# A change to a kernel

A Trainium2 kernel in raw Bass. Each change is traced through the code before it is run; then its result is given, and at the end why.

## The inputs

From the reference program:

~~~python
D_MODEL = 2048
BATCH = 1
SEQ = 256
DEPTH = 1
HEAD_DIM = 64
Q_BLOCK = 128
RMS_EPS = 1e-6
MASK_VALUE = -1e30
ALIBI_MAX_EXP = 8.0
FOX_HEADS = 7
NSA_HEADS = 8
NSA_KV_GROUPS = 2
NSA_CMP_LEN = 32
NSA_CMP_STRIDE = 16
NSA_SEL_BLOCK = 64
NSA_TOP_N = 16
NSA_WINDOW = 512
NSA_FORCE_SCORE = 1e4
DIL_CONFIGS = ((128, 1), (512, 4), (2048, 16))
DIL_HEADS_PER_GROUP = 3
DIL_HEADS = DIL_HEADS_PER_GROUP * len(DIL_CONFIGS)
DIFF_HEADS = 4
DIFF_QK_DIM = 64
DIFF_V_DIM = 2 * DIFF_QK_DIM
MIX_WIDTH = (FOX_HEADS + NSA_HEADS + DIL_HEADS) * HEAD_DIM + DIFF_HEADS * DIFF_V_DIM
D_FF = ((8 * D_MODEL + 3 * 256 - 1) // (3 * 256)) * 256
NSA_KV = NSA_KV_GROUPS * HEAD_DIM
N_IN = sum(w for _, w in IN_SPLITS)
CHUNK = 64
N_MEM = 256
NORM_EPS = 1e-6
NEG_INF = -1e30
A_HEADS = 8
A_HEAD_DIM = 128
A_WIDTH = A_HEADS * A_HEAD_DIM
A_LEFT_CHUNKS = 8
A_BAND = (A_LEFT_CHUNKS + 1) * CHUNK
REL_CLIP = 128
B_HEADS = 16
B_HEAD_DIM = 64
B_WIDTH = B_HEADS * B_HEAD_DIM
DECAY_LORA = 64
def setup_inputs(seed=0):
    out = dict(first_inputs(seed))
    for name, value in second_inputs(seed + 1).items():
        if name != "x":
            out[name + "_2"] = value
    return out
def setup_inputs(seed=0):
    import zlib
    import numpy as np
    out = dict(_drawn_inputs(seed))
    spreads = {}
    factors = {'norm_mix_g': 8.0,
     'norm_ffn_g': 7.757,
     'fox_f_bias': 3.138,
     'nsa_cmp_pos': 6.67,
     'diff_lambda': 3.861,
     'diff_subln_g': 8.0,
     'a_q_g_2': 8.0,
     'a_k_g_2': 8.0,
     'b_mu_w_2': 64.0,
     'b_k_k_2': 64.0,
     'b_k_a_2': 11.862,
     'b_ln_b_2': 22.434,
     'mem_norm_g_2': 8.0,
     'c_q_g_2': 8.0,
     'c_k_g_2': 8.0,
     'a_rel_bias_2': 8.0,
     'b_w2_2': 5.679,
     'b_ln_w_2': 4.788}
    for name, (base, spread) in spreads.items():
        noise = np.random.default_rng([zlib.crc32(name.encode()), seed]).standard_normal(out[name].shape)
        drawn = base * np.exp(spread * noise) if base else spread * noise
        out[name] = jnp.asarray(drawn.astype(out[name].dtype))
    for name, factor in factors.items():
        out[name] = (out[name] * factor).astype(out[name].dtype)
    return out
~~~

## The kernel

This version passes the check below. Parts that the changes do not touch are left out, as marked.

~~~python
import concourse.bass as bass
from concourse import mybir
from contextlib import ExitStack
import numpy as np
P = 128
SEQ = 256
TT = SEQ // P
D = 2048
KT = D // P
DH = 64
FOX, NSA, DIL, DIFF = 7, 8, 9, 4
N_CMP = 15
CMP_LEN, CMP_STRIDE = 32, 16
D_FF = 5632
KF = D_FF // P
CH = 512
LOAD = KT * CH
# ... lines 18 to 25 left out
N_ADA, N_EARLY, N_MID = 24, 8, 12
PLAN = {}
# ... lines 28 to 32 left out
        PLAN[name] = (at, n)
# ... lines 34 to 43 left out
N_CONST = place(CONST, ("ident", 128), ("ones", 128), ("tri", 128), ("valid", 2))
# ... lines 45 to 58 left out
GROUP_SEQ = [(0, 1), (0, 0), (1, 1), (1, 0), (0, 4), (0, 2), (0, 3), (1, 2), (1, 3), (0, 5), (0, 6), (1, 5), (1, 6), (1, 4)]
NSA_FIRST = (4, 2)
UNIT_ORDER = [(qt, p) for qt, g in GROUP_SEQ for p in GROUPS[g]]
N_ATT = len(UNIT_ORDER)
UNIT = LOAD // 4
N_BLOCK1 = PLAN["c_q"][0]
RING = 4
FILL = PLAN["a_qk"][0]
N_FILL, N_PRE, PRE_MM = 30, 160, 12
F_AV, F_B, F_Z, F_ZB, F_G = 4, 6, 12, 16, 18
W_IN_USED = 288
W_IN_ORDER = (7, 8, 0, 1, 4, 5, 2, 9, 10, 11, 3, 6)
# ... lines 71 to 76 stand in the diff
             for i in range(PLAN[name][1]) for q in range(per or (4, 4, 3)[i % 3])])
UNIT_AT = {at: g for g, at in enumerate(STREAM)}
END1 = len(STREAM)
N_C_Q = 4 * PLAN["c_q"][1]
LORA = END1 + N_C_Q
UPS_ORDER = (0, 2, 1)
def source_of(g):
    if g < END1:
        return STREAM[g]
    load, q = divmod(g - END1 - (g > LORA), 4)
    load += N_BLOCK1
    i = load - PLAN["ups"][0]
    if 0 <= i < 6:
        load = PLAN["ups"][0] + 2 * UPS_ORDER[i // 2] + i % 2
    return load, q
def unit_of(load, q=0):
    if load >= N_BLOCK1:
        g = END1 + 4 * (load - N_BLOCK1) + q
        return g + (g >= LORA)
    return UNIT_AT[load, q]
# ... lines 97 to 102 left out
FILL_BANKS = (0, 1, 6)
def plan_fill():
# ... lines 105 to 121 left out
    low = {at: [] for at in order}
# ... lines 123 to 125 left out
        first, first_low = (at_mm[v, 0], at_mm[v, 8]) if v < end else (len(order) - 1, len(order) - 1)
        for half in range(2):
# ... lines 128 to 130 left out
    for load in range(FILL, FILL + N_FILL):
        last = unit_of(load, 3)
# ... lines 133 to 137 left out
HOSTED = 4 * N_DENSE
HOSTED_LOADS = W_IN_ORDER[N_DENSE:]
HOSTED_UNITS = [(i, q, 4) for i in range(4) for q in range(4)] + [(4 + nb, q, 2) for nb in range(4) for q in range(2)]
LAST_HOSTED = HOSTED + len(HOSTED_UNITS)
N_STEPS = N_ATT + 4
STEP_MM = [12] * 32 + [9] * 16 + [8] * 3 + [24]
def plan_hosted():
# ... lines 145 to 157 left out
    assert u == LAST_HOSTED, u
    high = [[] for _ in range(N_STEPS)]
    low = [[] for _ in range(N_STEPS)]
    for v in range(HOSTED + 2, LAST_HOSTED + 2):
        n = at_mm[v - 2, PER_UNIT - 1]
        first, first_low = (at_mm[v, 0], at_mm[v, 8]) if v < LAST_HOSTED else (N_STEPS - 1, N_STEPS - 1)
        for half in range(2):
            high[min(n + half, first)].append((v, half))
            low[min(n + 1 + half, first_low)].append((v, half))
# ... lines 167 to 169 left out
            for m in range(TT):
                evict[min(at_mm[HOSTED + k, 12 * m + 11] + m, N_STEPS - 1)].append((i, m, HOSTED + k))
# ... lines 172 to 178 stand in the diff
ADA_READ_SLOT = {min(k + 4, 27): N_EARLY + m for m, k in enumerate(ADA_END[:-1])}
MID_SUM = {n + 2: N_EARLY + i // 8 for n, i in MID_PIECE.items() if i % 8 == 7}
# ... lines 181 to 249 left out
    def __init__(self, engine, semaphore, start=0):
        self.engine, self.semaphore, self.n = engine, semaphore, start
# ... lines 252 to 255 left out
    def wait(self):
        self.engine.wait_ge(self.semaphore, self.n)
def hybrid_blocks(nc, A, out):
    ctx = ExitStack()
    with ctx:
# ... lines 261 to 269 left out
        xn = sb("xn", TT, D)
        arena = sb("arena", 22000)
        cst = sb("cst", N_CONST)
        misc = sb("misc", 870)
        psum = ctx.enter_context(nc.psum_tensor("psum", [P, 8, CH], F32))
        ACC, TRB, OB = 0, 4, 6
# ... lines 276 to 312 left out
        g_row = arena[:, 14336:14336 + D]
        xT_flat = xT[:].rearrange("p k s -> p (k s)")
        g_row2, diag2 = xT_flat[:, 2048:4096], xT_flat[:, 0:2048].rearrange("p (k n) -> p k n", n=P)
        g_tmp2 = xn[:].rearrange("p m n -> p (m n)")[:, 0:1024].rearrange("p (m n) -> p m n", m=TT)
# ... lines 317 to 320 left out
        FFN_U, DOWN_U = unit_of(PLAN["ffn"][0]), unit_of(PLAN["down"][0])
# ... lines 322 to 325 left out
        h_lo_b = parts("h_low_b", at_byte["xn"] + 4 * 3072, KF - LO_A, SEQ)
        def h_low(k):
            return h_lo_a[:, k:k + 4] if k < LO_A else h_lo_b[:, k - LO_A:k - LO_A + 4]
        xn_flat = xn[:].rearrange("p m n -> p (m n)")
        silu_g, gu = xn_flat[:, 0:1024], xn_flat[:, 1024:2048].rearrange("p (m n) -> p m n", m=TT)
# ... lines 331 to 337 stand in the diff
            else:
                at = xn_flat[:, 2048:3072]
# ... lines 340 to 358 left out
        squares = fac[:, :, 0:8].rearrange("p m (a n) -> p m a n", a=2)
# ... lines 360 to 373 left out
        fd_part = [arena[:, at:at + 1024].rearrange("p (m n) -> p m n", m=TT) for at in (0, 1024, 4096, 5120)]
# ... lines 375 to 392 left out
        s_ = S
# ... lines 394 to 396 left out
        small0 = small(2)
        GROUP_END = [UNIT_ORDER.index((qt, GROUPS[g][-1])) for qt, g in GROUP_SEQ]
        DIL_AT = [GROUP_END[GROUP_SEQ.index((qt, 0))] for qt in range(TT)]
        DIFF_AT = [GROUP_END[GROUP_SEQ.index((qt, 6))] + 5 for qt in range(TT)]
# ... lines 401 to 471 left out
        ring = Wb[:, 0].rearrange("p (r n) -> p r n", r=RING)
        wb_byte = at_byte["xT"] - 4 * 2 * LOAD
        ring_lo = parts("unit_low", wb_byte, RING, UNIT)
        unit_hi = parts("unit_high", wb_byte + 4 * RING * UNIT, 2, UNIT)
        z_lo = parts("z_low", wb_byte + 4 * (RING + 2) * UNIT, KT, SEQ)
# ... lines 477 to 481 left out
        z_hi = parts("z_high", at_byte["xT"], KT, SEQ)
# ... lines 483 to 497 left out
        def pool_block2(pool):
            def repeated(dst, name, i=0, n=W3):
                return pool.dma_start(dst, A[name][i:i + 1, 0:n].broadcast_to([P, n]))
            pool.wait_ge(s_["unit_done"], DOWN_U)
# ... lines 502 to 508 stand in the diff
            pool.dma_start(vec[:, 176:176 + 512], A["vec2"][:, 0:512]).then_inc(s_["gain_in"], 16)
# ... lines 510 to 573 left out
            pool.dma_start(HF, x1_dram).then_inc(s_["x1_back"], 16)
        def act_block2(act, copy, final_squares, rounds, high, split_transposes, woven):
# ... lines 576 to 581 stand in the diff
            def read_c_q(i):
                act.wait_ge(s_["unit_done"], unit_of(PLAN["c_q"][0] + i, 3) + 1)
                copy(c_q[:, :, i * CH:(i + 1) * CH], psum[:, 2 * (i % 2):2 * (i % 2) + 2]).then_inc(s_["acc_free"], 1)
            def head_roots(n):
                act.wait_ge(s_["hroot_in"], n + 1)
                A_(hs_a, hs_a, ACT.Sqrt).then_inc(s_["hroot"], 1)
            def unit_exps(n, qt, t, from_psum):
                act.wait_ge(s_["scored"], n + 1)
                if n - U0 >= 2 and from_psum:
                    act.wait_ge(s_["pt_sum"], n - 1)
                for j in range(2):
                    nk = SEQ if from_psum else P * (qt + 1)
                    src = psum[:, SB + n % 2, j * SEQ:(j + 1) * SEQ] if from_psum else prob2[:, n % 2, j, 0:nk]
                    A_(prob2[:, n % 2, j, 0:nk], src, ACT.Exp, bias=nmax[:, qt, 2 * t + j:2 * t + j + 1],
                       accum_out=sums[:, qt, 2 * t + j:2 * t + j + 1]).then_inc(s_["exps"], 1)
# ... lines 597 to 602 left out
            def read_round(r, dst, factor=1.0):
                bank = TRB + rounds[0] % 2
# ... lines 605 to 617 left out
            act.wait_ge(s_["unit_done"], LORA + 1)
            copy(lora, psum[:, OB, 0:SEQ]).then_inc(s_["lora_raw"], 1)
            high(FILL_AHEAD[1])
            def half_high(g, half):
                if half == 0:
                    act.wait_ge(UNIT_IN[g % RING], 16 * (g // RING + 1))
                    act.wait_ge(s_["unit_done"], g - 1)
                c = slice(half * UNIT // 2, (half + 1) * UNIT // 2)
                copy(unit_hi[:, g % 2, c], ring[:, g % RING, c]).then_inc(s_["unit_high" if half else "unit_half"], 1)
# ... lines 627 to 715 left out
            def y_round(hi):
                bank = TRB + rounds[0] % 2
# ... lines 718 to 775 left out
        def pe_block2(pe, mm, transposes, unit, split_product, woven, first_load, rounds):
# ... lines 777 to 1027 left out
            base, acc = PLAN["ups"][0], FIRST_ACC["ups"]
            pe.wait_ge(s_["qt"], 8)
            pe.wait_ge(s_["fill_free"], 2 * N_FILL - 1)
            def up(s, q):
                hi, lo = yT[s // 4]
                if q == 0:
                    pe.wait_ge(s_["acc_free"], acc + s + 1)
# ... lines 1035 to 1056 left out
            pe.wait_ge(s_["acc_free"], FIRST_ACC["w_o"] + 1)
            w_o = unit_of(PLAN["w_o"][0])
            for q in range(4):
                pe.wait_ge(s_["tr_free"], rounds[0] - (4, 4, 2, 0)[q] if q else rounds[0] - 2)
                first_load(w_o + q, q)
# ... lines 1062 to 1070 stand in the diff
            step(V.tensor_scalar(root_bias, square_sum[:, :, 0], EPS / D, EPS * EPS, ALU.mult, ALU.add)); step.wait()
            V.scalar_tensor_tensor(roots[:, 0], square_sum[:, :, 1], 1.0 / D, root_bias, ALU.mult, ALU.add)\
# ... lines 1073 to 1077 left out
            scale_columns(h, roots[:, 0])
            def lows(name, first=0, count=None):
                base, n = PLAN[name]
                for load in range(base + first, base + (n if count is None else first + count)):
                    for q in range(4):
                        low(unit_of(load, q))
            for q in range(4):
# ... lines 1085 to 1090 stand in the diff
                w = W3 // heads
                step.wait()
# ... lines 1093 to 1098 left out
            def norm_scale(x, heads, n):
# ... lines 1100 to 1103 left out
                for m in range(TT):
                    step(V.tensor_tensor(th[:, m], xh[:, m], hs_r[:, m, 0:heads].unsqueeze(2).broadcast_to([P, heads, w]),
# ... lines 1106 to 1129 left out
            def finish(n, qt, t, w, y):
# ... lines 1131 to 1133 left out
                V.tensor_tensor(y[:, qt, 2 * t * w:(2 * t + 2) * w].rearrange("p (j d) -> p j d", j=2),
                                psum[:, OBS[n % 2], 0:2 * w].rearrange("p (j d) -> p j d", j=2),
                                f.unsqueeze(2).broadcast_to([P, 2, w]), ALU.mult).then_inc(s_["pv_read"], 1)
            def c_score(n, qt, t):
                dve.wait_ge(s_["scores"], n + 1)
                V.tensor_reduce(nmax[:, qt, 2 * t:2 * t + 2], psum[:, SB + n % 2].rearrange("p (j k) -> p j k", j=2), AX, ALU.max,
                                negate=True).then_inc(s_["scored"], 1)
# ... lines 1141 to 1187 left out
            acc = FIRST_ACC["c_q"]
# ... lines 1189 to 1323 left out
            def y_round(hi, lo):
                bank = TRB + z_rounds[0] % 2
# ... lines 1326 to 1329 left out
            for t in range(8):
# ... lines 1331 to 1391 left out
                for h2 in range(2):
                    hc = slice(t * P + h2 * DH, t * P + (h2 + 1) * DH)
                    bank = 2 + h2
# ... lines 1395 to 1445 left out
            ups, acc = unit_of(PLAN["ups"][0]), FIRST_ACC["ups"]
# ... lines 1447 to 1470 left out
                    V.tensor_tensor(xn[:, :, c], src, g, ALU.mult).then_inc(s_["acc_free"], 1)
# ... lines 1472 to 1474 left out
                    V.tensor_tensor(g, src, g, ALU.mult).then_inc(s_["acc_free"], 1)
# ... lines 1476 to 1484 left out
            acc = FIRST_ACC["w_o"]
# ... lines 1486 to 1493 left out
                    V.tensor_copy(small0[:, 0:1], cst[:, 0:1]).then_inc(s_["acc_free"], 1)
# ... lines 1495 to 1502 left out
        FIRST_ACC = {}
# ... lines 1504 to 1509 left out
        def _(sp):
# ... lines 1511 to 1520 left out
            for g in range(N_UNITS):
                if g < RING:
                    sp.wait_ge(s_["mem_done"], 16 - RING + g + 1)
                else:
                    sp.wait_ge(s_["unit_done"], g - RING + 1)
# ... lines 1526 to 1530 left out
                sp.dma_start(ring[:, g % RING], src).then_inc(UNIT_IN[g % RING], 16)
# ... lines 1532 to 1538 left out
        def _(pool):
# ... lines 1540 to 1557 left out
            pool.wait_ge(s_["acc_free"], FIRST_ACC["mem"] + 4 + 2)
            pool.dma_start(mem_dram, arena[:, 8192:8192 + TT * D]).then_inc(s_["mem_saved"], 16)
            pool.wait_ge(s_["tr_ready"], 16)
            for i in range(3, N_PIECES):
# ... lines 1562 to 1567 left out
                if i == 74:
                    pool.wait_ge(s_["piece_used"], 72)
# ... lines 1570 to 1576 stand in the diff
                else:
                    pool.wait_ge(s_["piece_used"], i - 2)
# ... lines 1579 to 1583 left out
        def _(act):
# ... lines 1585 to 1588 left out
            def square_sums(src, n):
                for m in range(TT):
                    nc.scalar.activation(xn[:, m], src[:, m], ACT.Square, accum_out=stat[:, m:m + 1])\
                      .then_inc(s_["stat_ready"], 1)
                act.wait_ge(s_["root_ready"], 2 * n + 1)
                nc.scalar.activation(rstd[:], stat[:], ACT.Sqrt).then_inc(s_["root_ready"], 1)
            def read_transposes(n_tiles, scale=None, bias=None, dst=None, factor=1.0):
                dst = xT if dst is None else dst
                for r in range(n_tiles // 2):
                    bank = TRB + rounds[0] % 2
# ... lines 1599 to 1611 left out
            def high(g):
                act.wait_ge(UNIT_IN[g % RING], 16 * (g // RING + 1))
                if g >= 2:
                    act.wait_ge(s_["unit_done"], g - 1)
                copy(unit_hi[:, g % 2], ring[:, g % RING]).then_inc(s_["unit_high"], 1)
            def split_transposes(n_tiles, dst, scale=None, bias=None, first=0):
                for r in range(first // 2, (first + n_tiles) // 2):
                    bank = TRB + rounds[0] % 2
# ... lines 1620 to 1634 left out
            def woven(g, dst, scale=None, bias=None):
                split_transposes(KT // 2, dst, scale, bias)
                for q in range(2, 4):
                    split_transposes(KT // 4, dst, scale, bias, first=q * 4)
                    high(g + q)
            def square_part(src, out_, a, nb):
                for m in range(TT):
# ... lines 1642 to 1652 stand in the diff
                act.wait_ge(s_["hg_ready"], nb + 1)
                square_part(g_tmp2, g_tmp2, 1, nb)
            act.wait_ge(s_["const_in"], 16)
            for i in range(2):
                copy(small0[:, i:i + 1], cst[:, 0:1]).then_inc(s_["acc_free"], 1)
# ... lines 1658 to 1665 left out
            def read_mem(i):
                act.wait_ge(s_["mem_done"], 4 * i + 4)
                copy(mem_out[:, :, i * CH:(i + 1) * CH], psum[:, 2 * (i % 2):2 * (i % 2) + 2])\
                    .then_inc(s_["acc_free"], 1)
# ... lines 1670 to 1674 left out
            base, acc = PLAN["w_in"][0], FIRST_ACC["w_in"]
# ... lines 1676 to 1684 left out
            def projected(pos):
                i = W_IN_ORDER[pos]
                act.wait_ge(s_["unit_done"], 4 * pos + 4)
                src = psum[:, 2 * (pos % 2):2 * (pos % 2) + 2]
                if i < 8:
                    copy(qk[:, 4 * i:4 * i + 4], src.rearrange("p b (c s) -> p (b c) s", s=SEQ),
                         scale=DH ** -0.5 if i < 4 else 1.0).then_inc(s_["acc_free"], 1)
# ... lines 1692 to 1694 left out
                copy(tm[:, :, (i - 8) * CH:(i - 7) * CH], src).then_inc(s_["acc_free"], 1)
            for pos in range(N_DENSE):
                for q in range(4):
# ... lines 1698 to 1701 left out
                    if (pos, q) == (2, 3):
                        act.wait_ge(s_["acc_free"], acc + 4)
# ... lines 1704 to 1730 left out
            def exps(n):
                qt, p = UNIT_ORDER[n]
                nk = keys(n)
                act.wait_ge(s_["scored"], n + 1)
                for j in range(2):
                    nc.scalar.activation(prob[:, n % 2, j, 0:nk], prob[:, n % 2, j, 0:nk], ACT.Exp,
                                         bias=nmax[:, qt, 2 * p + j:2 * p + j + 1],
                                         accum_out=sums[:, qt, 2 * p + j:2 * p + j + 1]).then_inc(s_["exps"], 1)
# ... lines 1739 to 1747 left out
            def diff_root(qt):
                act.wait_ge(s_["diff_in"], 2 * qt + 1)
                nc.scalar.activation(diff_ss[:, qt], diff_ss[:, qt], ACT.Sqrt).then_inc(s_["diff_in"], 1)
            def hosted_high(g, half):
                if half == 0:
                    act.wait_ge(UNIT_IN[g % RING], 16 * (g // RING + 1))
                    act.wait_ge(s_["unit_done"], g - 1)
                c = slice(half * UNIT // 2, (half + 1) * UNIT // 2)
                copy(unit_hi[:, g % 2, c], ring[:, g % RING, c]).then_inc(s_["unit_high" if half else "hosted_half"], 1)
            def hosted_read(i, m, g):
                if m == 0:
                    act.wait_ge(s_["hosted_done"], i + 1)
                else:
                    act.wait_ge(s_["unit_done"], g + 1)
# ... lines 1762 to 1768 stand in the diff
                    copy(tm[:, m, (load - 8) * CH:(load - 8) * CH + w], src[:, 0:w]).then_inc(s_["hosted_free"], 1)
                else:
                    copy(qk[:, 4 * load + 2 * m:4 * load + 2 * m + 2], src.rearrange("p (c s) -> p c s", s=SEQ),
                         scale=DH ** -0.5 if load < 4 else 1.0).then_inc(s_["hosted_free"], 1)
            def bank_round(r, bank):
                rounds[0] += 1
                act.wait_ge(s_["tr_ready"], rounds[0])
                copy(z_hi[:, 2 * r:2 * r + 2], psum[:, bank].rearrange("p (k s) -> p k s", k=2)).then_inc(s_["z_split"], 1)
            for n in range(N_STEPS):
                if 2 <= n < N_ATT + 2:
# ... lines 1779 to 1781 left out
                if n < N_ATT:
# ... lines 1783 to 1791 left out
                if n in FD_ROUNDS:
                    act.wait_ge(s_["unit_done"], unit_of(PLAN["w_in"][0] + HOSTED_LOADS[-1], FD_ROUNDS.index(n) // 2) + 1)
# ... lines 1794 to 1799 left out
            def read_g_row(n):
                act.wait_ge(s_["g_sum"], n + 1)
                copy(g_row2 if n else g_row, psum[:, 4:8].rearrange("p b n -> p (b n)")).then_inc(s_["g_row_ready"], 1)
# ... lines 1803 to 1811 left out
            nc.scalar.activation(rstd[:], stat[:], ACT.Sqrt).then_inc(s_["root_ready"], 1)
            act.wait_ge(s_["mod_ready"], 22)
            woven(FFN_U, z_hi, scale_col, mod[:, 48:64])
            acc = FIRST_ACC["ffn"]
            for v in range(END1 - FFN_U):
                i, u = divmod(v, 8)
                if i < 11 and u == 6:
                    act.wait_ge(s_["unit_done"], FFN_U + 8 * i + 4)
# ... lines 1820 to 1833 left out
        def _(pe):
            rounds = [0]
            def transposes(src, n_tiles, first=0):
                for r in range(first // 2, (first + n_tiles) // 2):
                    bank = TRB + rounds[0] % 2
# ... lines 1839 to 1848 left out
            def unit(g, k0, bank, first, last, x_hi_, x_lo_, width=CH):
                whi = unit_hi[:, g % 2].rearrange("p (k n) -> p k n", n=CH)
                wlo = ring_lo[:, g % RING].rearrange("p (k n) -> p k n", n=CH)
                pe.wait_ge(s_["unit_high"], g + 1)
                for i in range(PER_UNIT):
                    part, m, k = i // 8, i // 4 % 2, i % 4
                    w, x = ((whi, x_hi_), (whi, x_lo_), (wlo, x_hi_))[part]
                    if i == 16:
                        pe.wait_ge(s_["unit_low"], g + 1)
                    xk = x[(k0 + k) // 2][:, (k0 + k) % 2] if isinstance(x, list) else x[:, k0 + k]
                    ins = mm(psum[:, bank + m, 0:width], xk[:, m * P:(m + 1) * P], w[:, k, 0:width],
                             start=(first and i % 8 in (0, 4) and part == 0), stop=(last and part == 2 and k == 3),
                             skip_group_check=True)
                ins.then_inc(s_["unit_done"], 1)
# ... lines 1863 to 1894 left out
            def ada_sum(i):
                if i < N_EARLY:
                    pe.wait_ge(s_["early_used"], 2 * i + 2)
                    if i:
                        pe.wait_ge(s_["mod_ready"], i + (i > 8))
                else:
                    pe.wait_ge(s_["piece_used"], 8 * (i - N_EARLY + 1))
                    pe.wait_ge(s_["mod_ready"], i + 1 + (i >= N_EARLY + N_MID))
                for j in range(4):
                    ins = nc.tensor.matmul(psum[:, ada_bank(i), 508 + j:509 + j] if ada_bank(i) == SB else psum[:, ada_bank(i), j:j + 1],
                                           ada_buf(i)[:, j * P:(j + 1) * P], ones[:, 0:1], start=True, stop=True)
                ins.then_inc(s_["ada_sum"], 1)
# ... lines 1907 to 1945 left out
            base, acc = PLAN["w_in"][0], FIRST_ACC["w_in"]
            pe.wait_ge(s_["acc_free"], acc + 1)
            woven(xn, lambda c: None, 0, lambda g, q: unit_features(g, 4 * q, 0, q == 0, q == 3), made=1)
            for pos in range(1, N_DENSE):
                pe.wait_ge(s_["acc_free"], acc + pos + 1)
                for q in range(4):
# ... lines 1952 to 1960 left out
                    if (pos, q) == (4, 1):
                        pe.wait_ge(s_["logf_ready"], 1)
                        row = psum[0:FOX, TRB]
# ... lines 1964 to 1979 left out
            def scores(n):
# ... lines 1981 to 2001 left out
                for j in range(2):
                    f = 2 * t + j
                    if kind == "fd" and f < FOX:
                        bank = psum[:, SB + j, 0:nk]
# ... lines 2006 to 2051 left out
            def hosted(n):
                for g, a, b in HOSTED_PE[n]:
# ... lines 2054 to 2058 left out
                    if a == 0:
                        pe.wait_ge(s_["unit_high"], g + 1)
                    for u in range(a, b):
                        m, part, k = u // 12, u // 4 % 3, u % 4
                        w, x = ((whi, z_hi), (whi, z_lo), (wlo, z_hi))[part]
                        if u == 8:
                            pe.wait_ge(s_["unit_low"], g + 1)
                        j = 2 * i + m
                        if q == 0 and u in (0, 12):
# ... lines 2068 to 2073 left out
                            else:
                                pe.wait_ge(s_["acc_free"], acc + N_DENSE + 1)
                        bank = psum[:, FILL_BANKS[j % 3]]
                        first, last = q == 0 and u in (0, 12), q == of - 1 and u in (11, 23)
# ... lines 2078 to 2087 left out
                    if b == PER_UNIT:
                        ins.then_inc(s_["unit_done"], 1)
            def bank_round(r, bank):
# ... lines 2091 to 2093 left out
                for j in range(2):
                    for m in range(TT):
                        k = 2 * r + j
                        ins = nc.tensor.transpose(psum[:, bank, (2 * j + m) * P:(2 * j + m + 1) * P],
                                                  o[:, m, k * P:(k + 1) * P], ident)
                ins.then_inc(s_["tr_ready"], 1)
            for n in range(N_STEPS):
                hosted(n)
                if n < N_ATT:
                    scores(n)
                if 2 <= n < N_ATT + 2:
                    transpose_probs(n - 2)
                if 3 <= n < N_ATT + 3:
                    values(n - 3)
                if n in FD_ROUNDS:
# ... lines 2109 to 2117 stand in the diff
                    pe.wait_ge(s_["pv_read"], len(GROUP_SEQ) - 1)
                    transposes(o, KT // 4, 12)
            def g_rows(n):
# ... lines 2121 to 2123 left out
                    ins = nc.tensor.matmul(psum[:, 4 + b], ones, of[:, 4 * b:4 * b + 4].rearrange("p k n -> p (k n)"),
                                           start=True, stop=True)
# ... lines 2126 to 2132 stand in the diff
            w_out_unit(0, True, False)
            pe.wait_ge(s_["o_ready"], 3)
# ... lines 2135 to 2137 left out
            pe.wait_ge(s_["tr_free"], rounds[0])
            w_out_unit(2, False, True)
# ... lines 2140 to 2147 stand in the diff
                i, u = divmod(v, 8)
                g = FFN_U + v
                if i < 11:
                    if u % 4 == 0:
                        pe.wait_ge(s_["acc_free"], acc + 2 * i + u // 4 + 1)
                    if v == 0:
                        pe.wait_ge(s_["g_row_ready"], 1)
                        woven(xn, lambda c: pe.wait_ge(s_["norm_ready"], 4 + 2 * c + 2), g, first_load)
                    elif v >= 4:
                        unit(g, 4 * (u % 4), 2 * (u // 4), u % 4 == 0, u % 4 == 3, z_hi, z_lo)
                    if v in ADA_SUM_AT:
                        ada_sum(ADA_SUM_AT[v])
                else:
                    nb, k = divmod(g - DOWN_U, DOWN_K)
                    if k == 0:
                        pe.wait_ge(s_["acc_free"], FIRST_ACC["down"] + nb + 1)
# ... lines 2164 to 2168 left out
                if 1 <= i <= 11 and u == 2:
                    pe.wait_ge(s_["acc_free"], acc + 2 * i + 2)
# ... lines 2171 to 2173 left out
        def _(dve):
            step = Steps(dve, s_["dve_step"])
            V = nc.vector
            def rms(n, width=D):
                dve.wait_ge(s_["stat_ready"], 2 * n + 2)
# ... lines 2179 to 2183 left out
            def scale_columns(src, by):
# ... lines 2185 to 2193 left out
            z_rounds = [0]
            def split_transposes(n_tiles, hi, lo, scale=None, first=0):
                for r in range(first // 2, (first + n_tiles) // 2):
                    bank = TRB + z_rounds[0] % 2
# ... lines 2198 to 2208 left out
            def split_affine(bias, first):
                for r in range(first // 2, first // 2 + 2):
                    bank = TRB + z_rounds[0] % 2
# ... lines 2212 to 2221 left out
            def low(g):
                dve.wait_ge(s_["unit_high"], g + 1)
                V.tensor_tensor(ring_lo[:, g % RING], ring[:, g % RING], unit_hi[:, g % 2].bitcast(F32), ALU.subtract)\
                    .then_inc(s_["unit_low"], 1)
# ... lines 2226 to 2269 left out
            def ada_read(i):
                dve.wait_ge(s_["ada_sum"], i + 1)
                a = VEC["ada_b"][0]
                V.tensor_tensor(mod[:, 4 * i:4 * i + 4], psum[:, SB, 508:512] if ada_bank(i) == SB else psum[:, ada_bank(i), 0:4], vec[:, a + 4 * i:a + 4 * i + 4],
                                ALU.add).then_inc(s_["mod_ready"], 1)
# ... lines 2275 to 2305 left out
            acc = FIRST_ACC["w_in"]
# ... lines 2307 to 2403 left out
            def finish(G):
# ... lines 2405 to 2427 left out
                if g <= 4:
# ... lines 2429 to 2434 left out
                    tmp = items(ada_tmp if add else o[:, qt, 1024:1536], DH)
                    V.tensor_tensor(tmp, items(bank_of(G), DH), f.unsqueeze(2).broadcast_to([P, 8, DH]), ALU.mult)\
                        .then_inc(s_["pv_read"], 1)
                    if add:
                        dve.wait_ge(s_["pv_read"], G + 1)
                        step(V.tensor_tensor(dst, dst, tmp, ALU.add)); step.wait()
# ... lines 2441 to 2443 left out
                tmp = ada_tmp.rearrange("p (h a d) -> p h a d", h=2, a=2)
                V.tensor_tensor(items(ada_tmp, 2 * DH), items(bank_of(G), 2 * DH),
                                f.unsqueeze(2).broadcast_to([P, 4, 2 * DH]), ALU.mult).then_inc(s_["pv_read"], 1)
# ... lines 2447 to 2449 left out
                step(V.tensor_tensor(dst, tmp[:, :, 0], tmp[:, :, 1], ALU.add)); step.wait()
# ... lines 2451 to 2458 left out
            def diff_scale(qt):
                od = o[:, qt, 1536:2048].rearrange("p (h d) -> p h d", h=DIFF)
                dve.wait_ge(s_["diff_in"], 2 * qt + 2)
                step(V.reciprocal(diff_ss[:, qt], diff_ss[:, qt])); step.wait()
                dve.wait_ge(s_["subln_ready"], 1)
                for f in range(DIFF):
                    ins = V.scalar_tensor_tensor(od[:, f], od[:, f], diff_ss[:, qt, f:f + 1], v_("subln"), ALU.mult, ALU.mult)
                    if f < DIFF - 1 or qt == 0:
                        step(ins)
                step.wait()
                if qt:
                    ins.then_inc(s_["o_ready"], 1)
            def hosted_low(g, half):
                dve.wait_ge(s_["unit_high"] if half else s_["hosted_half"], g + 1 if half else g - (HOSTED + 2) + 1)
                c = slice(half * UNIT // 2, (half + 1) * UNIT // 2)
                ins = V.tensor_tensor(ring_lo[:, g % RING, c], ring[:, g % RING, c], unit_hi[:, g % 2, c].bitcast(F32),
                                      ALU.subtract)
                if half:
                    ins.then_inc(s_["unit_low"], 1)
            def bank_round(r, bank):
                z_rounds[0] += 1
                dve.wait_ge(s_["z_split"], z_rounds[0])
                V.tensor_tensor(z_lo[:, 2 * r:2 * r + 2], psum[:, bank].rearrange("p (k s) -> p k s", k=2),
                                z_hi[:, 2 * r:2 * r + 2].bitcast(F32), ALU.subtract).then_inc(s_["tr_free"], 1)
            def o_made():
                step.wait()
                V.tensor_copy(small0[:, 0:1], cst[:, 0:1]).then_inc(s_["o_ready"], 1)
# ... lines 2486 to 2498 stand in the diff
                    finish(G)
# ... lines 2500 to 2503 left out
                if n in FD_ROUNDS:
                    bank_round(FD_ROUNDS.index(n), FILL_BANKS[2])
                if n == N_ATT + 2:
# ... lines 2507 to 2514 stand in the diff
            V.scalar_tensor_tensor(scale_col[:], mod[:, 64:80], 1.0, v_("norm_ffn"), ALU.add, ALU.mult)\
                .then_inc(s_["mod_ready"], 1)
            def g_diag(n, col):
# ... lines 2518 to 2552 stand in the diff
            dve.wait_ge(s_["root_ready"], 6)
            step(V.reciprocal(rstd[:], rstd[:])); step.wait()
            scale_columns(h, rstd)
            def down_residual(nb):
                dve.wait_ge(s_["g_row_ready"], 2)
# ... lines 2558 to 2564 stand in the diff
                    .then_inc(s_["hg_ready"], 1)
            for q in range(4):
# ... lines 2567 to 2572 stand in the diff
                if v >= 4:
                    low(FFN_U + v)
                if 1 <= i <= 11 and u == 1:
                    dve.wait_ge(s_["unit_done"], FFN_U + 8 * i)
                    dve.wait_ge(s_["acc_free"], acc + 2 * i + 1)
                    dve.wait_ge(s_["tr_ready"], R_FFN + 2 * (i - 1))
                    V.tensor_tensor(gu, silu_g.rearrange("p (m n) -> p m n", m=TT), psum[:, 2:4], ALU.mult)\
                        .then_inc(s_["acc_free"], 1)
                if 1 <= i <= 11 and u == 5:
                    split_transposes(4, h_hi[:, 4 * (i - 1):4 * i], h_low(4 * (i - 1)))
                if v in PIECE_AT:
                    ada_pieces(PIECE_AT[v])
                if v in ADA_READ_AT:
                    ada_read(ADA_READ_AT[v])
                if v == DOWN_U - FFN_U + 2:
                    dve.wait_ge(s_["mod_ready"], 26)
                    dve.wait_ge(s_["unit_done"], DOWN_U)
                    g_diag(1, 80)
                nb, k = divmod(FFN_U + v - DOWN_U, DOWN_K)
# ... lines 2592 to 2598 stand in the diff
    one = {k: (v[0] if v.ndim and v.shape[0] == 1 else v) for k, v in f.items()}
    loads = np.zeros((N_LOADS, P, LOAD), np.float32)
    def put(name, w, first=0):
        t = tiles(w)
        loads[PLAN[name][0] + first:PLAN[name][0] + first + len(t), :, :t.shape[2]] = t
    ada = tiles(one["ada_w"])
    early = ada[:N_EARLY].reshape(N_EARLY, P, 2, LOAD // 2).transpose(0, 2, 1, 3)
    loads[PLAN["ada_b"][0]:PLAN["ada_b"][0] + PLAN["ada_b"][1]] = ada[N_EARLY:]
    put("w_in", take(one["w_in"], w_in_columns()))
    put("w_out", one["w_out"][w_out_rows()])
    fa, _ = PLAN["ffn"]
    loads[fa:fa + 22:2] = tiles(one["ffn_w_gate"])
    loads[fa + 1:fa + 22:2] = tiles(one["ffn_w_up"])
    da, _ = PLAN["down"]
    down = tiles(one["ffn_w_down"]).reshape(4, P, KF, CH)
    for nb in range(4):
# ... lines 2615 to 2655 left out
def block2_arrays(one):
    q, k = np.arange(SEQ)[:, None], np.arange(SEQ)[None]
    rel = np.concatenate([one["a_rel_bias_2"], np.full((8, 1), NEG, np.float32)], 1)
    index = np.where(k // 64 <= q // 64, np.clip(q - k, -128, 128) + 128, 257)
# ... lines 2660 to 2684 left out
~~~

## The check

Each version is built for the chip and then run in the instruction-level simulator with its race detector on. The run must end, and the outputs must be finite and agree with the reference within bounds. A version can fail by a data race, a semaphore race, a deadlock, NaN or inf, wrong values, a read of memory that it has not written, or a refusal by the build. The simulator fills memory that was never written with NaN and refuses most reads of bytes that still belong to an earlier tile.

## Change 1, to the kernel above

~~~diff
--- before.py
+++ after.py
@@ -71,6 +71,7 @@
 N_DENSE = 8
 W_OUT_ORDER = ([(nb, q) for nb in range(4) for q in range(2)]
                + [(1, 3), (0, 3), (0, 2), (1, 2), (2, 2), (2, 3), (3, 2), (3, 3)])
+W_OUT_BANK = (0, 2, 6, 0)
 STREAM = ([(PLAN["w_in"][0] + i, q) for i in W_IN_ORDER for q in range(4)]
           + [(PLAN["w_out"][0] + nb, q) for nb, q in W_OUT_ORDER]
           + [(PLAN[name][0] + i, q) for name, per in (("ffn", 4), ("down", 0))
@@ -172,7 +173,7 @@
     return parts, high, low, evict
 HOSTED_PE, HOSTED_HIGH, HOSTED_LOW, HOSTED_EVICT = plan_hosted()
 SLOT_PIECE = [range(k * 56 // 27, (k + 1) * 56 // 27) for k in range(27)] + [range(0)]
-MID_AT = ([*range(0, 8)] + [*range(9, 17)] + [*range(18, 26)] + [*range(33, 41)] + [*range(42, 50)])
+MID_AT = ([*range(0, 8)] + [*range(9, 17)] + [*range(18, 26)] + [*range(27, 35)] + [*range(36, 44)])
 MID_PIECE = {n: 56 + k for k, n in enumerate(MID_AT)}
 ADA_END = [next(k for k in range(28) if 8 * m + 7 in SLOT_PIECE[k]) for m in range(7)]
 ADA_SUM_SLOT = {min(k + 2, 27): N_EARLY + m for m, k in enumerate(ADA_END)}
@@ -331,7 +332,7 @@
         def ada_piece(i):
             if i < 72:
                 at = arena[:, 12288 + i % 3 * 1024:12288 + (i % 3 + 1) * 1024]
-            elif i < 80:
+            elif i < 88:
                 at = arena[:, (0, 1024, 4096)[i % 3]:(1024, 2048, 5120)[i % 3]]
             elif i < 8 * N_MID:
                 at = (xT_flat[:, 3072:4096], Wb[:, 1, 3 * UNIT:3 * UNIT + 1024], Wb[:, 1, 3 * UNIT + 1024:4 * UNIT])[i % 3]
@@ -502,7 +503,7 @@
             repeated(early_row, "final_g", 0, D).then_inc(s_["row_early"], 16)
             pool.dma_start(final_col, A["final_g"].rearrange("o (k p) -> p (o k)", p=P), allow_slow_non_contiguous=True)\
                 .then_inc(s_["col_in"], 16)
-            pool.wait_ge(s_["h_ready"], 8)
+            pool.wait_ge(s_["h_ready"], 9)
             repeated(final_row, "final_g", 0, D).then_inc(s_["final_in"], 16)
             pool.wait_ge(s_["mem_saved"], 16)
             pool.dma_start(arena[:, R0:R0 + TT * D], mem_dram).then_inc(s_["mem_in"], 16)
@@ -576,6 +577,7 @@
             A_ = nc.scalar.activation
             for q in range(2):
                 high(END1 + q)
+            A_(small0[:, 1:2], cst[:, P:P + 1], ACT.Sqrt)
             final_squares(3)
             act.wait_ge(s_["root_ready"], 7)
             A_(roots, roots, ACT.Sqrt).then_inc(s_["root_ready"], 1)
@@ -1062,9 +1064,9 @@
                 if q == 0:
                     merged_transposes(3)
             split_product("w_o", 1)
-        def dve_block2(dve, step, scale_columns, split_transposes, z_rounds, low):
+        def dve_block2(dve, step, scale_columns, split_transposes, z_rounds, low, low_half):
             V = nc.vector
-            low(END1)
+            low_half(END1, 0)
             dve.wait_ge(s_["stat_ready"], 28)
             step(V.tensor_reduce(square_sum, squares, AX, ALU.add)); step.wait()
             step(V.tensor_scalar(roots[:, 1], square_sum[:, :, 0], 1.0 / D, EPS, ALU.mult, ALU.add))
@@ -1085,6 +1087,8 @@
                 split_transposes(KT // 4, z_hi, z_lo, v_("norm_2"), first=4 * q)
                 if q:
                     low(END1 + q)
+                else:
+                    low_half(END1, 1)
             def norm_square(x):
                 step(V.tensor_tensor(X1, x, x, ALU.mult))
             def norm_sum(heads, n):
@@ -1570,7 +1574,8 @@
                     nc.gpsimd.dma_start(arena[:, 12288:12288 + a], A["tabs"][:, 0:a]).then_inc(s_["tabs_in1"], 16)
                 if i == 72:
                     pool.wait_ge(s_["scored"], 16)
-                if i == 80:
+                if i == 88:
+                    pool.wait_ge(s_["piece_used"], 86)
                     pool.wait_ge(s_["unit_done"], HOSTED + 4 * len(HOSTED_LOADS))
                 elif i >= 8 * N_MID:
                     pool.wait_ge(s_["piece_used"], i)
@@ -1642,11 +1647,13 @@
                     nc.scalar.activation(out_[:, m], src[:, m], ACT.Square, accum_out=squares[:, m, a, nb:nb + 1])\
                       .then_inc(s_["stat_ready"], 1)
             def mixer_squares(nb):
-                act.wait_ge(s_["h_ready"], nb + 1)
                 c = slice(nb * CH, (nb + 1) * CH)
-                square_part(h[:, :, c], xn[:, :, c], 0, nb)
+                for m in range(TT):
+                    act.wait_ge(s_["h_ready"], nb + 1 + (nb == 3 and m))
+                    nc.scalar.activation(xn[:, m, c], h[:, m, c], ACT.Square, accum_out=squares[:, m, 0, nb:nb + 1])\
+                      .then_inc(s_["stat_ready"], 1)
             def final_squares(nb):
-                act.wait_ge(s_["h_ready"], 4 + nb + 1)
+                act.wait_ge(s_["h_ready"], 5 + nb + 1)
                 if nb:
                     act.wait_ge(s_["stat_ready"], 12 + 4 * nb)
                 square_part(h[:, :, nb * CH:(nb + 1) * CH], junk, 0, nb)
@@ -1762,7 +1769,7 @@
                 src = psum[:, FILL_BANKS[(2 * i + m) % 3]]
                 load = HOSTED_LOADS[i] if i < len(HOSTED_LOADS) else None
                 if load is None:
-                    act.wait_ge(s_["piece_used"], 80)
+                    act.wait_ge(s_["piece_used"], 88)
                     copy(fd_part[i - len(HOSTED_LOADS)][:, m], src).then_inc(s_["hosted_free"], 1)
                 elif load >= 8:
                     w = W_IN_USED if load == 11 else CH
@@ -2109,9 +2116,6 @@
                     if n == FD_ROUNDS[0]:
                         pe.wait_ge(s_["hosted_free"], 6)
                     bank_round(FD_ROUNDS.index(n), FILL_BANKS[2])
-                if n >= N_ATT and n in MID_SUM:
-                    pe.wait_ge(s_["scored"], N_ATT)
-                    ada_sum(MID_SUM[n])
                 if n == N_ATT + 2:
                     pe.wait_ge(s_["o_ready"], 2)
                     pe.wait_ge(s_["pt_ready"], N_ATT)
@@ -2126,7 +2130,7 @@
                 ins.then_inc(s_["g_sum"], 1)
             def w_out_unit(k, first, last):
                 nb, q = W_OUT_ORDER[len(W_OUT_ORDER) - 8 + k]
-                unit(LAST_HOSTED + k, 4 * q, 2 * (nb % 2), first, last, z_hi, z_lo)
+                unit(LAST_HOSTED + k, 4 * q, W_OUT_BANK[nb], first, last, z_hi, z_lo)
             pe.wait_ge(s_["scored"], N_ATT)
             pe.wait_ge(s_["tr_free"], rounds[0])
             pe.wait_ge(s_["mod_ready"], N_EARLY + N_MID + 1)
@@ -2140,8 +2144,10 @@
             g_rows(0)
             w_out_unit(3, False, True)
             for k in range(4, 8):
-                if k % 2 == 0:
-                    pe.wait_ge(s_["acc_free"], FIRST_ACC["w_out"] + k // 2 + 1)
+                if k == 4:
+                    pe.wait_ge(s_["g_row_ready"], 1)
+                elif k == 6:
+                    pe.wait_ge(s_["acc_free"], FIRST_ACC["w_out"] + 3)
                 w_out_unit(k, k % 2 == 0, k % 2 == 1)
             acc = FIRST_ACC["ffn"]
             for v in range(END1 - FFN_U):
@@ -2486,13 +2492,13 @@
             for n in range(N_ATT + 4):
                 if n < N_ATT:
                     score(n)
+                if n - 1 in DIFF_AT:
+                    diff_scale(DIFF_AT.index(n - 1))
                 if n < N_STEPS:
                     for g, half in HOSTED_LOW[n]:
                         hosted_low(g, half)
                 if n in DIL_AT:
                     dil_top(DIL_AT.index(n))
-                if n - 2 in DIFF_AT:
-                    diff_scale(DIFF_AT.index(n - 2))
                 if n - 4 in GROUP_END:
                     G = GROUP_END.index(n - 4)
                     qt, g = GROUP_SEQ[G]
@@ -2507,8 +2513,6 @@
                     split_transposes(KT // 4, z_hi, z_lo, first=12)
                 if n in MID_PIECE:
                     ada_pieces(MID_PIECE[n])
-                if n >= N_ATT and n in MID_SUM:
-                    ada_read(MID_SUM[n])
                 if n + 1 < N_ATT:
                     fox_table(n + 1)
             dve.wait_ge(s_["mod_ready"], 21)
@@ -2518,35 +2522,62 @@
                 V.tensor_tensor(diag2 if n else diag[:], ident.unsqueeze(1).broadcast_to([P, KT, P]),
                                 mod[:, col:col + KT].unsqueeze(2).broadcast_to([P, KT, P]), ALU.mult)\
                     .then_inc(s_["g_diag"], 1)
-            def residual(name, n, nb):
-                acc = FIRST_ACC[name]
-                row, tmp = (g_row2, g_tmp2) if n else (g_row, fd_part[nb])
+            def w_out_residual(nb):
+                dve.wait_ge(s_["unit_done"], unit_of(PLAN["w_out"][0] + nb, 2 if nb < 2 else 3) + 1)
+                acc = FIRST_ACC["w_out"]
+                tmp = fd_part[nb]
+                c = slice(nb * CH, nb * CH + CH)
+                bank = psum[:, W_OUT_BANK[nb]:W_OUT_BANK[nb] + 2]
+                row = g_row[:, c].unsqueeze(1).broadcast_to([P, TT, CH])
+                if nb == 3:
+                    for m in range(TT):
+                        ins = V.tensor_tensor(tmp[:, m], bank[:, m], g_row[:, c], ALU.mult)
+                        if m:
+                            ins.then_inc(s_["acc_free"], 1)
+                            dve.wait_ge(s_["acc_free"], acc + nb + 3)
+                        else:
+                            step(ins)
+                            step.wait()
+                        V.tensor_tensor(h[:, m, c], h[:, m, c], tmp[:, m], ALU.add).then_inc(s_["h_ready"], 1)
+                    dve.wait_ge(s_["h_ready"], 5)
+                    return
+                V.tensor_tensor(tmp, tmp, bank, ALU.add).then_inc(s_["acc_free"], 1)
+                dve.wait_ge(s_["acc_free"], acc + nb + 3)
+                step(V.tensor_tensor(tmp, tmp, row, ALU.mult)); step.wait()
+                V.tensor_tensor(h[:, :, c], h[:, :, c], tmp, ALU.add).then_inc(s_["h_ready"], 1)
+                dve.wait_ge(s_["h_ready"], nb + 1)
+            def first_half_residual(nb):
+                c = slice(nb * CH, nb * CH + CH)
+                tmp = fd_part[nb]
+                step(V.tensor_tensor(tmp, tmp, g_row[:, c].unsqueeze(1).broadcast_to([P, TT, CH]), ALU.mult)); step.wait()
+                step(V.tensor_tensor(h[:, :, c], h[:, :, c], tmp, ALU.add)); step.wait()
+            def residual(nb):
+                acc = FIRST_ACC["down"]
                 c = slice(nb * CH, nb * CH + CH)
                 s = nb % 2
-                row = row[:, c].unsqueeze(1).broadcast_to([P, TT, CH])
-                if n:
-                    V.tensor_tensor(tmp, psum[:, 2 * s:2 * s + 2], row, ALU.mult).then_inc(s_["acc_free"], 1)
-                else:
-                    V.tensor_tensor(tmp, tmp, psum[:, 2 * s:2 * s + 2], ALU.add).then_inc(s_["acc_free"], 1)
+                row = g_row2[:, c].unsqueeze(1).broadcast_to([P, TT, CH])
+                V.tensor_tensor(g_tmp2, psum[:, 2 * s:2 * s + 2], row, ALU.mult).then_inc(s_["acc_free"], 1)
                 dve.wait_ge(s_["acc_free"], acc + nb + 3)
-                if not n:
-                    step(V.tensor_tensor(tmp, tmp, row, ALU.mult)); step.wait()
-                V.tensor_tensor(h[:, :, c], h[:, :, c], tmp, ALU.add).then_inc(s_["h_ready"], 1)
-                dve.wait_ge(s_["h_ready"], 4 * n + nb + 1)
+                V.tensor_tensor(h[:, :, c], h[:, :, c], g_tmp2, ALU.add).then_inc(s_["h_ready"], 1)
+                dve.wait_ge(s_["h_ready"], 5 + nb + 1)
+            def low_half(g, half):
+                dve.wait_ge(s_["unit_high"], g + 1)
+                c = slice(half * UNIT // 2, (half + 1) * UNIT // 2)
+                ins = V.tensor_tensor(ring_lo[:, g % RING, c], ring[:, g % RING, c], unit_hi[:, g % 2, c].bitcast(F32), ALU.subtract)
+                if half:
+                    ins.then_inc(s_["unit_low"], 1)
             split_transposes(KT // 4, z_hi, z_lo, first=8)
             low(LAST_HOSTED + 2)
             g_diag(0, 32)
             low(LAST_HOSTED + 3)
             dve.wait_ge(s_["g_row_ready"], 1)
-            def w_out_residual(nb):
-                dve.wait_ge(s_["unit_done"], unit_of(PLAN["w_out"][0] + nb, 2 if nb < 2 else 3) + 1)
-                residual("w_out", 0, nb)
             for g in range(LAST_HOSTED + 4, FFN_U):
                 low(g)
                 if g - LAST_HOSTED - 4 in (0, 1, 3):
                     w_out_residual({0: 0, 1: 1, 3: 2}[g - LAST_HOSTED - 4])
+            first_half_residual(3)
             w_out_residual(3)
-            low(FFN_U)
+            low_half(FFN_U, 0)
             dve.wait_ge(s_["stat_ready"], 12)
             step(V.tensor_reduce(stat[:], squares[:, :, 0], AX, ALU.add)); step.wait()
             V.tensor_scalar(stat[:], stat[:], 1.0 / D, EPS, ALU.mult, ALU.add).then_inc(s_["root_ready"], 1)
@@ -2558,7 +2589,7 @@
                 dve.wait_ge(s_["unit_done"], DOWN_U + (nb + 1) * DOWN_K)
                 if nb:
                     dve.wait_ge(s_["stat_ready"], 12 + 4 * nb)
-                residual("down", 1, nb)
+                residual(nb)
                 c = slice(nb * CH, nb * CH + CH)
                 dve.wait_ge(s_["row_early"], 16)
                 V.tensor_tensor(g_tmp2, h[:, :, c], early_row[:, c].unsqueeze(1).broadcast_to([P, TT, CH]), ALU.mult)\
@@ -2567,6 +2598,8 @@
                 split_affine(mod[:, 48:64], 4 * q)
                 if q:
                     low(FFN_U + q)
+                else:
+                    low_half(FFN_U, 1)
             acc = FIRST_ACC["ffn"]
             for v in range(END1 - FFN_U):
                 i, u = divmod(v, 8)
@@ -2592,7 +2625,7 @@
                 if nb > 0 and k == 1:
                     down_residual(nb - 1)
             down_residual(3)
-            dve_block2(dve, step, scale_columns, split_transposes, z_rounds, low)
+            dve_block2(dve, step, scale_columns, split_transposes, z_rounds, low, low_half)
     return nc
 def layout(inputs):
     f = {k: np.asarray(v) for k, v in inputs.items()}
~~~

### Trace

1. The hunks in order.
   - New table `W_OUT_BANK = (0, 2, 6, 0)`.
   - `MID_AT` now puts pieces 80..87 at steps 27..34 and 88..95 at 36..43. It was 33..40 and 42..49.
   - `ada_piece`: pieces 80..87 use arena 0, 1024, 4096.
   - Pool waits `h_ready` 9. A dummy Sqrt goes into `small0[:, 1:2]`.
   - `low(END1)` is split into halves.
   - The pool special case moves from piece 80 to 88, with `piece_used` 86 added.
   - `mixer_squares` waits per m, and `final_squares` counts from 5.
   - `hosted_read` waits `piece_used` 88.
   - PE and DVE lose the late `ada_sum`/`ada_read`, with PE's `scored` wait. The waits at k=4 and k=6 change.
   - `diff_scale` moves one step earlier, ahead of `hosted_low`.
   - The residuals are rewritten, nb=3 in parts, and `low(FFN_U)` is split.

2. Step numbers. `STEP_MM` has 32+16+3+1 = 52 entries, so N_ATT = 48. Its sum is 384+144+24+24 = 576, which is 24 units of 24. `MID_SUM` keys become 9, 18, 27, 36, 45, where they were 9, 18, 27, 42, 51. Only 51 was ≥ 48, so the removed blocks served only that key. Key 45 falls to the in-attention path that served 42; its lines are left out. The removed `scored` wait stands again before the w_out units: `pe.wait_ge(s_["scored"], N_ATT)`.

3. Is the accumulation buffer reused too soon? Old spacing: last piece 40, sum 42, next first piece 42. New spacing: 25/27/27 and 34/36/36, the same relation as 7/9/9. `ada_sum(19)` waits `piece_used` 96, and piece 95 is used at step 43. The last sum is at 45, so `mod_ready` 21 after the loop can still be reached.

4. Do pieces 80..87 overwrite live data in the arena? With load i of `qk` taking 4·256 = 1024 words, arena 0, 1024 and 4096 match loads 0, 1 and 4, which pieces 72..79 already replaced after `scored` 16. Hosted loads are 10, 11, 3, 6, so their `qk` writes go to other blocks. The later owner is `fd_part`, at the same words. Its first copy is i=4, m=0, at count 17·24+11 = 419, which is step 32+35//9 = 35. ACT waits `piece_used` 88 there, and DVE uses piece 87 at step 34. DVE steps up to 34 need nothing from ACT step 35, so the wait both protects and ends.

5. Piece 88 goes to `Wb[:, 1, 3 * UNIT:...]`, inside `z_lo` for k 8..15, if Wb is the two LOADs before xT as `wb_byte` indicates. It waits for `unit_done` HOSTED+16, so the four hosted w_in loads are finished, and later hosted w_out units have q 0..1, k 0..7. `piece_used` 86 means piece 85 is used, the same distance as `i - 2`. Piece 80 now takes the else branch with 78, ordinary rotation. Pieces 88..95 are consumed by DVE step 43, while the transposes of k 12..15 come at step 50 after `o_ready` 2.

6. `diff_scale` at n-1. Group sizes that fit 48 units are four for g ≤ 4 and two for 5 and 6. This gives (0,6) ending at 39 and (1,6) at 43, so DIFF_AT = 44, 48. `finish` for those runs at 43 and 47, and `diff_scale` now at 45 and 49. ACT's call line for `diff_root` is left out. At ACT step 44 or 48 it would need only DVE work through that step, since `HOSTED_HIGH` depends on PE units whose lows are at or before it. The `o_ready` increment moves from 50 to 49; the `finish` after it is at 51, so the value 2 still stands for the diff part.

7. Banks of w_out. The order k0..k7 is (1,3), (0,3), (0,2), (1,2), (2,2), (2,3), (3,2), (3,3). nb=2 writes banks 6 and 7, which `g_rows(0)` filled and ACT reads. PE waits `g_row_ready` 1 before k4, and that increment sits on the copy of `psum[:, 4:8]`. Attention readers of 6 and 7 had to be done before `g_rows` itself.

   nb=3 writes banks 0 and 1, last read by nb=0. With two seed increments, the first release brings `acc_free` to acc+3, exactly what k6 waits for. DVE releases nb=0 after `low` of k4, and k4 does not need k6, so no cycle forms.

8. Does FFN overwrite banks 0 and 1 before nb=3 is read? At v=0 PE waits FIRST_ACC["ffn"]+1, i.e. three w_out releases, while nb=3 is the fourth. That count alone is insufficient now. But v=0 goes through `woven(xn, lambda c: pe.wait_ge(s_["norm_ready"], 4 + 2 * c + 2), ...)`. Those `norm_ready` values follow `scale_columns(h, rstd)`, which DVE issues after `w_out_residual(3)` and its `h_ready` 5 wait. Matmuls into bank 0 follow transposes of that normalized data. The order is therefore transitive. v ≥ 4 with bank 2 waits acc+2, all four.

9. Arithmetic of nb=3. `first_half_residual(3)` adds fd·g to h, with a step wait after each operation. Then bank·g is added per m. fd_part[3] was copied by ACT before its `read_g_row(0)`; the ACT queue is strict FIFO, and DVE has waited `g_row_ready` 1. m=0: product, step wait, h add, `h_ready` 4. m=1: product increments `acc_free` to acc+6, wait acc+nb+3 = acc+6, h add, `h_ready` 5. The Trainium skill warns that a same-engine read after write needs a wait; each product has one before its add.

10. `h_ready` consumers. `nb + 1 + (nb == 3 and m)` gives 1, 2, 3, then 4 for m=0 and 5 for m=1, matching the halves written. Down increments are 6..9: DVE waits 5+nb+1, ACT the same, Pool 9. Every increment is on DVE, in order. Other waits on this semaphore, if any, are in left-out lines.

11. Half lows. `low_half(g, 0)` carries no increment, and half 1 increments `unit_low` after it on the same strict FIFO queue. Can PE need `unit_low` before DVE reaches half 1? DVE reaches it after the split of tiles 0..3, which needs only transposes and ACT copies. The first FFN or block 2 unit needs those z tiles anyway. `first_load` is left out. ACT's `high(g+2)` waits `unit_done` g+1, so `unit_hi` is not replaced between the halves. The nested function is defined before its calls and is passed to `dve_block2`.

12. The dummy Sqrt reads the ones column of `cst` and writes SBUF column 1 of `small0`; DVE's printed writes use column 0. Operands are legal on ScalarE.

13. Weighing. No printed line shows a fault. The riskiest new access is nb=3's use of banks 0 and 1 against the FFN's first unit, closed by the `norm_ready` wait inside `woven`. Residual doubt lies in the unseen attention path for sums at 36 and 45, `first_load`, and the ACT step of `diff_root`. The forecast is that the version passes.

Verdict before the run: it passes the check (chance of passing: 82 in 100).

### Result

The version passed the check. It also gave the right result on a Trainium2 chip.

## Why change 1 passed

A near version failed with a semaphore race:

~~~text
SemaphoreRace: DVE (I-19170) waits for semaphore $125 ada_in1 >= 528, which can be met by Pool (I-1045) (incremented it to 528) and also by Pool (I-1051) (incremented it to 544): on hardware the wait may pass after either.
~~~

From that version to this one:

~~~diff
--- before.py
+++ after.py
@@ -1576,4 +1576,5 @@
                     pool.wait_ge(s_["scored"], 16)
                 if i == 88:
+                    pool.wait_ge(s_["piece_used"], 86)
                     pool.wait_ge(s_["unit_done"], HOSTED + 4 * len(HOSTED_LOADS))
                 elif i >= 8 * N_MID:
~~~

The easiest place to break is the Pool load of piece 88, the first that skips the ordinary wait. Pieces 80..87 now sit at steps 27..34, so piece 85 is used at DVE step 32. The special branch waits for `unit_done` HOSTED + 16. Those 16 hosted units are 384 counts of `STEP_MM` (12 a step for 32 steps), which end in PE step 31. That count can therefore arrive before DVE has waited for piece 85.

The near version lacked only `pool.wait_ge(s_["piece_used"], 86)`. Its message gives the rule: a wait for `ada_in1` >= 528 must not be open to the increment to 544 as well, as it is when that increment is ordered neither after the wait nor after the increment to 528. The two increments are likely pieces 85 and 88, since both leave remainder 1 by 3 and one load adds 16; the lines that pick the semaphore are left out. With the line, pieces 0..85 are used before load 88 is issued, so DVE has passed that wait. The Trainium skill gives the same danger for two DMAs in flight on one semaphore.

The destinations differ (arena 1024 against `Wb[:, 1, 3 * UNIT:...]`), which fits a semaphore race and no data race. In the kernel before the change the special piece was 80, and piece 77 was used at step 23, well before step 31. That distance likely protected it.

The trace in hindsight. The forecast was right. Step 5 comes nearest to the cause: it reads `piece_used` 86 as "piece 85 is used, the same distance as `i - 2`". It treats the place as a question of buffers, though. It does not compare PE step 31 with DVE step 32, nor ask whether two loads raise one semaphore, and step 13 names the reuse of banks 0 and 1 as the riskiest access instead.



Steps 3, 6, 8, 10 and 11 lean on left-out lines: the attention-path sums, the `diff_root` call, where `norm_ready` is raised, other `h_ready` waits, and `first_load`. The pass settles the doubts of step 13 about these for the simulator, and the separate chip run gave the right result.

To carry over. When prefetched pieces are rescheduled and one load has its own wait branch, check that this branch still proves that the consumer has passed its wait for the previous load on the same semaphore, or that the new load's increment comes after the previous load's, even where the two destinations differ.
